# A change to a kernel

A Trainium2 kernel in Tile. Each change is traced through the code before it is run; then its result is given, and at the end why.

## The inputs

From the reference program:

~~~python
D_MODEL = 1024
BATCH = 1
SEQ = 256
DEPTH = 2
GRID_W = 64
CTX_LEN = 256
NORM_EPS = 1e-6
N_MOD = 6
D_RNN = 1024
LRU_HEADS = 16
LRU_BW = D_RNN // LRU_HEADS
LRU_C = 8.0
CONV_W = 4
CONV_LEFT = 2
RET_HEADS = 8
RET_DK = 64
RET_DV = 128
RET_CHUNK = 128
ATT_HEADS = 16
ATT_KV_HEADS = 4
ATT_HD = 64
ATT_WIN = 128
ATT_BLOCK = 128
ROPE_BASE = 10000.0
N_GROUPS = 4
EXPERTS_PER_GROUP = 8
N_EXPERTS = N_GROUPS * EXPERTS_PER_GROUP
TOP_K = 2
D_EXPERT = 512
MOE_BLOCK = 128
N_BRANCHES = 3
IN_SPLITS = (D_RNN, D_RNN, RET_HEADS * RET_DK, RET_HEADS * RET_DK, RET_HEADS * RET_DV,
             RET_HEADS * RET_DV, ATT_HEADS * ATT_HD, ATT_KV_HEADS * ATT_HD, ATT_KV_HEADS * ATT_HD,
             N_BRANCHES * D_MODEL)
D_IN = sum(IN_SPLITS)
CTX_STATE_PARTS = (0, 3, 4, 7, 8)
kernel_name = 'hybrid_lru_retention_swa_hmoe_dit'
~~~

The reference program's inputs, by name, type and shape:

~~~text
x: float32 [1, 256, 1024]
c: float32 [1, 1024]
ctx: float32 [1, 256, 1024]
c_ctx: float32 [1024]
w_mod: float32 [2, 1024, 6144]
b_mod: float32 [2, 6144]
norm1_g: float32 [2, 1024]
norm2_g: float32 [2, 1024]
w_in: float32 [2, 1024, 9728]
lru_conv_w: float32 [2, 4, 1024]
lru_conv_b: float32 [2, 1024]
lru_wa: float32 [2, 2, 16, 64, 64]
lru_ba: float32 [2, 2, 1024]
lru_wx: float32 [2, 2, 16, 64, 64]
lru_bx: float32 [2, 2, 1024]
lru_lambda: float32 [2, 2, 1024]
ret_lambda: float32 [2, 2, 8]
attn_sink: float32 [2, 16]
w_branch_a: float32 [2, 1024, 1024]
w_branch_b: float32 [2, 1024, 1024]
w_branch_c: float32 [2, 1024, 1024]
w_out: float32 [2, 1024, 1024]
router_group_w: float32 [2, 1024, 4]
router_group_b: float32 [2, 4]
router_expert_w: float32 [2, 1024, 32]
router_expert_b: float32 [2, 32]
expert_w_gate: float32 [2, 32, 1024, 512]
expert_w_up: float32 [2, 32, 1024, 512]
expert_w_down: float32 [2, 32, 512, 1024]
final_norm_g: float32 [1024]
~~~

## The kernel

This version passes the check below. Parts that the changes do not touch are left out, as marked.

~~~python
import collections
import math
from contextlib import ExitStack
import numpy as np
import concourse.bass as bass
import concourse.tile as tile
from concourse import mybir
from concourse._compat import with_exitstack
F32 = mybir.dt.float32
F32R = mybir.dt.float32r
I32 = mybir.dt.int32
AF = mybir.ActivationFunctionType
ALU = mybir.AluOpType
AX = mybir.AxisListType
P = 128
D = 1024
KT = D // P
SEG = 256
DEPTH = 2
EPS = 1e-6
D_IN = 9728
C_AX, C_AY, C_BQ, C_BK, C_BV, C_BG, C_CQ, C_CK, C_CV, C_GATE = (
    0, 1024, 2048, 2560, 3072, 4096, 5120, 6144, 6400, 6656)
NE = 32
DE = 512
CAP = 64
NEG = -1e30
RET_ORDER = [[[], [], [], [], ["k0", "q0", "v0", "g0", "v1", "g1", "k1", "q1", "v2", "g2", "v3", "g3"]],
             [["k0"], ["v0"], ["v1"], ["k1"], ["q0", "g0", "g1", "q1", "v2", "g2", "v3", "g3"]]]
RET_ORDER = [[[(s[0], int(s[1])) for s in part] for part in parts] for parts in RET_ORDER]
def _const_table():
    f32 = np.float32
    cols, at = [], {}
    def put(name, a):
        a = np.asarray(a, f32).reshape(P, -1)
        at[name] = (sum(c.shape[1] for c in cols), a.shape[1])
        cols.append(a)
    def inv(dim):
        return (f32(10000.0) ** (-(np.arange(0, dim, 2, dtype=f32) / f32(dim)))).astype(f32)
# ... lines 40 to 43 left out
    base = np.where((dd < 32)[:, None], row[None, :], col[None, :]).astype(f32)
    def rot(half):
        r = np.zeros((P, P), f32)
        for m in range(P):
            if m % (2 * half) < half:
                r[m + half, m] = -1.0
            else:
                r[m - half, m] = 1.0
        return r
    for x, ang, half in (("r", pos[None, :] * inv(64)[dd % 32][:, None], 32),
                         ("a", base * inv(32)[dd % 16][:, None], 16)):
# ... lines 55 to 70 left out
def body(ctx: ExitStack, tc: tile.TileContext, A, cst, at, out):
    nc = tc.nc
    sb = ctx.enter_context(tc.tile_pool(name="sb", bufs=1))
    psp = ctx.enter_context(tc.tile_pool(name="psp", bufs=8, space=bass.MemoryType.PSUM))
    BUFS = {"uT": 4, "yhl": 4, "y32": 2, "mg": 2, "raw": 2, "ws": 6, "dc": 1, "t4": 7, "t2": 11, "da": 1}
    SIZE = {"uT": 2048, "yhl": 2048, "y32": 2048, "mg": 2048, "raw": 2048, "ws": 1024, "dc": 2048, "t4": 1024,
            "t2": 512, "da": 640}
    cnt = [0]
    def T(tag, shape, dt=F32, name=None):
        cnt[0] += 1
        n = int(np.prod(shape[1:]))
        if tag in BUFS:
            assert n <= SIZE[tag], (tag, shape)
            return sb.tile(list(shape), dt, tag=tag, bufs=BUFS[tag], name=f"{name or tag}_{cnt[0]}",
                           padded_shape=[P, *shape[1:]] if shape[0] != P else None)
        return sb.tile(list(shape), dt, tag=tag, name=f"{name or tag}_{cnt[0]}")
    def S(shape, dt=F32, name="sm", bufs=2):
        cnt[0] += 1
        return sb.tile(list(shape), dt, tag=name, bufs=bufs, name=f"{name}_{cnt[0]}")
    def PS(shape, name="ps"):
        cnt[0] += 1
        return psp.tile(list(shape), F32, tag="ps", bufs=8, name=f"{name}_{cnt[0]}")
    act, dve, pool, pe = nc.scalar, nc.vector, nc.gpsimd, nc.tensor
    NCOL, NDR, NDA = cst.shape[1], at["cosa"][0], at["id"][0]
    cs = sb.tile([P, NCOL - NDA], F32, tag="cst", name="cst")
    nc.sync.dma_start(cs, cst[:, NDA:])
    dcs = {}
    def load_tables():
        dcs["r"] = T("dc", [P, NDR], name="dcr")
        nc.sync.dma_start(dcs["r"], cst[:, :NDR])
        dcs["a"] = T("da", [P, at["am"][0] - NDR], name="dca")
        nc.sync.dma_start(dcs["a"], cst[:, NDR:at["am"][0]])
    def load_mask():
        am = T("t2", [P, 2, P], name="am")
        nc.sync.dma_start(am, cst[:, at["am"][0]:NDA].rearrange("p (t n) -> p t n", t=2))
        dve.tensor_copy(amr, am)
    def C(name):
        o, n = at[name]
        if o >= NDA:
            return cs[:, o - NDA:o - NDA + n]
        return dcs["r"][:, o:o + n] if o < NDR else dcs["a"][:, o - NDR:o - NDR + n]
    amr = sb.tile([P, 2, P], F32R, tag="amr", name="amr")
    ident = C("id")
    identr = sb.tile([P, P], F32R, tag="identr", name="identr")
    dve.tensor_copy(identr, ident)
    ones = sb.tile([P, P], F32, tag="ones", name="ones")
    dve.memset(ones, 1.0)
    mhalf = sb.tile([P, 16], F32, tag="mhalf", name="mhalf")
    dve.memset(mhalf, -0.5)
    def rsqrt(dst, src, scale, n):
        pool.tensor_scalar(dst, src, scale, EPS, op0=ALU.mult, op1=ALU.add)
        pool.tensor_tensor(dst, dst, mhalf[:, :n].rearrange("p (a b) -> p a b", b=dst.shape[2])
                           if len(dst.shape) == 3 else mhalf[:, :n], op=ALU.pow)
    hd = tc.dram_tile([SEG, D], F32, name="h_dram")
    def src_rows(L, t):
        if L == 0:
            return A["ctx"][0, t * P:(t + 1) * P] if t < 2 else A["x"][0, (t - 2) * P:(t - 1) * P]
        return hd[(t - 2) * P:(t - 1) * P]
    class Dense:
        def __init__(self, seq):
            self.seq, self.at, self.raws, self.parts = seq, 0, {}, {}
        def load(self, upto):
            for i in range(len(self.raws), min(upto + 1, len(self.seq))):
                w2d, c0 = self.seq[i]
                self.raws[i] = T("raw", [P, 8, 256])
                nc.sync.dma_start(self.raws[i], w2d[:, c0:c0 + 256].rearrange("(k p) n -> p k n", p=P))
        def split(self, upto):
            for i in range(len(self.parts), min(upto + 1, len(self.seq))):
                self.load(i)
                raw, his, los = self.raws[i], [], []
                for kh in range(2):
                    hi = T("ws", [P, 4, 256], F32R, name="whi")
                    lo = T("ws", [P, 4, 256], F32R, name="wlo")
                    act.copy(hi, raw[:, 4 * kh:4 * kh + 4])
                    dve.tensor_sub(lo, raw[:, 4 * kh:4 * kh + 4], hi.bitcast(F32))
                    his.append(hi)
                    los.append(lo)
                self.parts[i] = his, los
        def ahead(self):
            self.load(self.at + 1)
            self.split(self.at)
        def step(self):
            i = self.at
            self.at += 1
            self.split(i)
            self.load(i + 2)
            self.split(i + 1)
            return self.parts[i]
        def T(self, x, n0, n1):
            xhi, xlo = x
            his, los = self.step()
            ps = [PS([P, n1 - n0], "pT") for _ in range(2)]
            for kh in range(2):
                for j in range(2):
                    for k in range(4):
                        kk = 4 * kh + k
                        wh, wl = his[kh][:, k, j * P:(j + 1) * P], los[kh][:, k, j * P:(j + 1) * P]
                        pe.matmul(ps[j], wh, xhi(kk)[:, n0:n1], start=kk == 0, stop=False)
                        pe.matmul(ps[j], wh, xlo(kk)[:, n0:n1], start=False, stop=False)
                        pe.matmul(ps[j], wl, xhi(kk)[:, n0:n1], start=False, stop=kk == 7)
                    tick()
            return ps
# ... lines 173 to 215 left out
    def dense_list(L):
# ... lines 217 to 222 left out
        def br(x, nm):
            return [s for dc in range(4) for s in ((w, C_GATE + D * x + 256 * dc), (A[nm][L], 256 * dc))]
        def cq(g):
            return [(w, C_CQ + 256 * g)]
# ... lines 227 to 229 left out
        return seq + [(A["w_out"][L], 256 * n) for n in range(4)]
    dns = [Dense(dense_list(L)) for L in range(DEPTH)]
    sT = sb.tile([P, 8, 32], F32, tag="sT", name="sT")
    dve.memset(sT, 0.0)
    craw = S([P, 2, 8], name="craw", bufs=1)
    nc.sync.dma_start(craw[:, 0], A["c"].rearrange("b (p k) -> p (b k)", k=8))
# ... lines 236 to 238 left out
    dve.scalar_tensor_tensor(cth, cth, 1.0, craw, op0=ALU.add, op1=ALU.mult)
    dve.tensor_scalar(sT[:, :, 0:2].rearrange("p k m -> p m k"), cth, 0.5, None, op0=ALU.mult)
    hs = {}
    for t in range(4):
        hs[t] = T("t4", [P, D], name="h0")
        nc.sync.dma_start(hs[t], src_rows(0, t))
    def load_mod0(i, half, kq, tag):
        w = T(tag, [P, 4, 512], name="wmod")
        nc.sync.dma_start(w, A["w_mod"][0, :, i * D + 512 * half:i * D + 512 * half + 512]
                          .rearrange("(p k) n -> p k n", k=8)[:, 4 * kq:4 * kq + 4])
        return w
    def load_mod(L, i, kq, tag):
        w = T(tag, [P, 2, D], name="wmod")
        nc.sync.dma_start(w, A["w_mod"][L, :, i * D:(i + 1) * D]
                          .rearrange("(p k) n -> p k n", k=8)[:, 2 * kq:2 * kq + 2])
        return w
    def load_bias(L, i):
        bt = T("t2", [P, SEG], name="bmod")
        pool.memset(bt, 0.0)
        for m in range(2):
            src = A["b_mod"][L, i * D:(i + 1) * D]
            if L == 0 and i < 2:
                nc.sync.dma_start(bt[m::32, :].rearrange("g (h n) -> g h n", h=2),
                                  src.rearrange("(h g n) -> g h n", h=2, g=4))
            else:
                nc.sync.dma_start(bt[m::32, :], src.rearrange("(g n) -> g n", g=4))
        return bt
    wmod, bmod = {}, {}
    rows, lam_all = [T("t2", [96, P], name="rows") for _ in range(DEPTH)], T("t2", [P, 64], name="lam")
    sinkb = sb.tile([P, 32], F32, tag="sinkb", name="sinkb")
    def load_small(n):
        if n == 2:
            for dst, nm in ((lam_all[:, 32:64], "ret_lambda"), (sinkb, "attn_sink")):
                nc.sync.dma_start(dst, bass.AP(tensor=A[nm].tensor, offset=A[nm].offset, ap=[[0, P], [1, 32]]))
            return
        L = 0 if n < 2 else 1
        for o, nr, nm in (((0, 8, "norm1_g"), (8, 32, "lru_conv_w"), (40, 8, "lru_conv_b")) if n == 0 else
                          ((48, 16, "lru_ba"), (64, 16, "lru_bx"), (80, 16, "lru_lambda")) if n == 1 else
                          ((0, 8, "norm1_g"), (8, 32, "lru_conv_w"), (40, 8, "lru_conv_b"), (48, 16, "lru_ba"),
                           (64, 16, "lru_bx"), (80, 16, "lru_lambda"))):
            src = A[nm][L] if len(A[nm].shape) == 2 else A[nm][L].rearrange("j d -> (j d)")
            nc.sync.dma_start(rows[L][o:o + nr, :], src.rearrange("(r c) -> r c", c=P))
    for n, tag in enumerate(["yhl"] * 4 + ["y32"] * 2 + ["mg"] * 2):
        half, i, kq = n // 4, 1 - n // 2 % 2, n % 2
        wmod[i, half, kq] = load_mod0(i, half, kq, tag)
        if n in (0, 2):
            bmod[1 - n // 2] = load_bias(0, 1 - n // 2)
        if n < 4:
            load_small(n)
        if n in (3, 5):
            dns[0].load(n // 2 - 1)
    vec = []
    for L in range(DEPTH):
        ps = PS([P, 96])
        pe.transpose(ps, rows[L], ident[:96, :96])
        vt = sb.tile([P, 96], F32, tag=f"vec{L}", name=f"vec{L}")
        dve.tensor_copy(vt, ps)
        dve.tensor_scalar(vt[:, 48:80], vt[:, 48:80], 0.5, None, op0=ALU.mult)
        dve.tensor_copy(lam_all[:, 16 * L:16 * L + 16], vt[:, 80:96])
        vec.append(vt)
    sp = sb.tile([P, 64], F32, tag="sp", name="sp")
    if True:
        mx, ab, kf, r, e, w = (T("t2", [P, 64], name=f"spx{i}") for i in range(6))
        ki = T("t2", [P, 64], I32, name="spi")
        MAGIC = 12582912.0
        dve.tensor_scalar(mx, lam_all, -1.0, 0.0, op0=ALU.mult, op1=ALU.max)
        dve.scalar_tensor_tensor(ab, lam_all, -1.0, lam_all, op0=ALU.mult, op1=ALU.max)
        dve.tensor_scalar(ab, ab, 87.0, None, op0=ALU.min)
        dve.tensor_scalar(kf, ab, 1.0 / math.log(2.0), MAGIC, op0=ALU.mult, op1=ALU.add)
        dve.tensor_scalar(kf, kf, -MAGIC, None, op0=ALU.add)
        hi = 0.693145751953125
        dve.scalar_tensor_tensor(r, kf, -hi, ab, op0=ALU.mult, op1=ALU.add)
        dve.scalar_tensor_tensor(r, kf, -(math.log(2.0) - hi), r, op0=ALU.mult, op1=ALU.add)
        act.activation(e, r, AF.Exp, scale=-0.25)
        dve.tensor_mul(e, e, e)
        dve.tensor_mul(e, e, e)
        dve.tensor_scalar(ki, kf, -8388608.0, 127 * 8388608.0, op0=ALU.mult, op1=ALU.add)
        dve.tensor_mul(e, e, ki.bitcast(F32))
        dve.tensor_scalar(r, e, 2.0, None, op0=ALU.add)
        dve.reciprocal(r, r)
        dve.tensor_mul(e, e, r)
        dve.tensor_mul(r, e, e)
        dve.tensor_scalar(w, r, 1.0 / 17, None, op0=ALU.mult)
        for n in (15, 13, 11, 9, 7, 5, 3):
            dve.scalar_tensor_tensor(w, w, 1.0 / n, r, op0=ALU.add, op1=ALU.mult)
        dve.scalar_tensor_tensor(w, w, 1.0, e, op0=ALU.add, op1=ALU.mult)
        dve.scalar_tensor_tensor(sp, w, 2.0, mx, op0=ALU.mult, op1=ALU.add)
    spm = sb.tile([P, 2, 32], F32, tag="spm", name="spm")
    dve.tensor_scalar(spm[:, 0], sp[:, :32], -2.0, None, op0=ALU.mult)
    dve.tensor_scalar(spm[:, 1], sp[:, :32], -4.0, None, op0=ALU.mult)
    nsp = sb.tile([P, 32], F32, tag="nsp", name="nsp")
    dve.tensor_scalar(nsp, sp[:, 32:64], -1.0, None, op0=ALU.mult)
    mod_d = [[tc.dram_tile([2, D], F32, name=f"modd{L}_{i}") for i in range(6)] for L in range(DEPTH)]
    modT = [[None] * 6 for _ in range(DEPTH)]
    def mod_vec(L, i):
        ps = PS([P, SEG], "psmod")
        bt = None
        for kq in range(4):
            w = load_mod(L, i, kq, "mg")
            for k in range(2):
                for g in range(4):
                    pe.matmul(ps[32 * g:32 * g + 32], sT[:, 2 * kq + k], w[:, k, g * SEG:(g + 1) * SEG],
                              start=(kq == 0 and k == 0), stop=(kq == 3 and k == 1), tile_position=(0, 32 * g))
            if kq == 2:
                bt = load_bias(L, i)
            yield
        mr = T("t2", [P, SEG], name="modrow")
        dve.tensor_add(mr, ps, bt)
        yield
        if i < 2:
            pt = PS([P, 2, P], "pst")
            for c in range(2):
                pe.transpose(pt[:, c], mr[:, c * P:(c + 1) * P], ident)
            mt = S([P, 2, 4, 2], name=f"modT{i}", bufs=2)
            dve.tensor_copy(mt.rearrange("p m g c -> p c g m"),
                            pt.rearrange("p c (g x) -> p c g x", g=4)[:, :, :, 0:2])
            modT[L][i] = mt.rearrange("p m g c -> p m (g c)")
        else:
            for m in range(2):
                nc.sync.dma_start(mod_d[L][i][m].rearrange("(g n) -> g n", g=4), mr[m::32, :])
        yield
    def mod_half(i, half):
        ps = PS([P, P], "psmod")
        for kq in range(2):
            w = wmod.pop((i, half, kq))
            for k in range(4):
                for g in range(4):
                    pe.matmul(ps[32 * g:32 * g + 32], sT[:, 4 * kq + k], w[:, k, g * P:(g + 1) * P],
                              start=kq + k == 0, stop=kq == 1 and k == 3, tile_position=(0, 32 * g))
        mr = T("t2", [P, P], name="modrow")
        dve.tensor_add(mr, ps, bmod[i][:, half * P:(half + 1) * P])
        pt = PS([P, P], "pst")
        pe.transpose(pt, mr, ident)
        if half == 0:
            modT[0][i] = S([P, 2, 8], name=f"modT{i}", bufs=2)
        dve.tensor_copy(modT[0][i][:, :, 4 * half:4 * half + 4].rearrange("p m g -> p g m"),
                        pt.rearrange("p (g x) -> p g x", g=4)[:, :, 0:2])
    def bcast(dst, dram_row):
        nc.sync.dma_start(dst, bass.AP(tensor=dram_row.tensor, offset=dram_row.offset, ap=[[0, P], [1, D]]))
    soon, pend, fills, ticks, rate = collections.deque(), collections.deque(), [iter(())], [0], [1.0]
    def tick():
        ticks[0] += 1
        while soon:
            soon.popleft()()
        for _ in range(int(ticks[0] * rate[0]) - int((ticks[0] - 1) * rate[0])):
            if pend:
                pend.popleft()()
        if ticks[0] % 4:
            next(fills[0], None)
    def drain():
        while soon:
            soon.popleft()()
        while pend:
            pend.popleft()()
    def staged(units, step):
        rows = collections.defaultdict(list)
        for u, stages in enumerate(units):
            for off, order, fn in stages:
                rows[u * step + off].append((order, u, fn))
        return [[f for _, _, f in sorted(rows[n], key=lambda r: r[:2])] for n in range(min(rows), max(rows) + 1)]
    def push(rows):
        for fs in rows:
            pend.append(lambda fs=fs: [f() for f in fs])
    def split(dst_hi, dst_lo, src):
        act.copy(dst_hi, src)
        dve.tensor_sub(dst_lo, src, dst_hi.bitcast(F32))
    def rope_T(ps, scale, n0, kind, name, then=None, dst=None):
        x = T("t2", [P, 512], name=name) if dst is None else dst
        act.activation(x[:, n0:], ps, AF.Copy, scale=scale)
        def rest():
            pr = PS([P, SEG], "prot")
            pe.matmul(pr, C("rot" + kind), x[:, SEG:], start=True, stop=True)
            tmp = T("t2", [P, SEG], name="rtmp")
            dve.tensor_mul(tmp, pr, C("sin" + kind))
            dve.tensor_mul(x[:, SEG:], x[:, SEG:], C("cos" + kind))
            dve.tensor_add(x[:, SEG:], x[:, SEG:], tmp)
            if then:
                then(x)
        soon.append(rest)
        return x
    def rms_scale(x, junk):
        ss = S([P, 1], name="ss", bufs=4)
        act.activation(junk, x, AF.Square, accum_out=ss)
        rs = S([P, 1], name="rs", bufs=4)
        rsqrt(rs, ss, 1.0 / D, 1)
        return rs
    def norm1(L, hs):
        vt = vec[L]
        xs = {}
        xt = [T("uT", [P, 2, D], name="xn") for _ in range(2)]
        rs = {}
        for t in range(5):
            if t < 4:
                xs[t] = xt[t // 2][:, t % 2]
                rs[t] = rms_scale(hs[t], xs[t])
            if t:
                if (t - 1 < 2) if L else t % 2:
                    act.activation(xs[t - 1], hs[t - 1], AF.Copy, scale=rs[t - 1])
                else:
                    dve.tensor_scalar(xs[t - 1], hs[t - 1], rs[t - 1], None, op0=ALU.mult)
        hi, lo = [], []
        for _ in range(2):
            hi.append(T("uT", [P, 4, 512], F32R, name="uhi"))
            lo.append(T("uT", [P, 4, 512], F32R, name="ulo"))
        us, early = {}, modT[L][0] is None
        pss = [PS([P, 4, P], "psu") for _ in range(8)]
        for t in range(4):
            for k in range(8):
                pe.transpose(pss[k][:, t], xs[t][:, k * P:(k + 1) * P], ident)
        for k in range(8):
            us[k] = pss[k]
            if early:
                us[k] = T("t2", [P, 4, P], name="u")
                (act.copy if k % 2 else dve.tensor_copy)(us[k], pss[k])
        a1 = S([P, 2, 8], name="a1")
        def modulate(half, n):
            if early:
                for i in (1, 0):
                    mod_half(i, half)
            s1, ck = modT[L][0], slice(4 * half, 4 * half + n)
            dve.scalar_tensor_tensor(a1[:, :, ck], modT[L][1][:, :, ck], 1.0, vt[:, None, ck].to_broadcast([P, 2, n]),
                                     op0=ALU.add, op1=ALU.mult)
            for k in range(4 * half, 4 * half + n):
                u = us[k] if early else T("t2", [P, 4, P], name="u")
                act.activation(u[:, 0:2], us[k][:, 0:2], AF.Identity, scale=a1[:, 1, k:k + 1], bias=s1[:, 1, k:k + 1])
                dve.tensor_scalar(u[:, 2:4], us[k][:, 2:4], a1[:, 0, k:k + 1], s1[:, 0, k:k + 1],
                                  op0=ALU.mult, op1=ALU.add)
                split(hi[k // 4][:, k % 4], lo[k // 4][:, k % 4], u.rearrange("p t n -> p (t n)"))
        modulate(0, 4 if early else 8)
        if early:
            dns[0].between = lambda: modulate(1, 4)
        return (lambda k: hi[k // 4][:, k % 4]), (lambda k: lo[k // 4][:, k % 4])
    lru_w = {}
    def load_lru_w(L, c):
        wb = lru_w[L, c] = T("t4", [P, 2, 4, P], name="lruw")
        pool.memset(wb, 0.0)
        for di in range(2):
            for ty, nm in enumerate(("lru_wa", "lru_wx")):
                for par in range(2):
                    nc.sync.dma_start(
                        wb[64 * par:64 * par + 64, :, 2 * di + ty, 64 * par:64 * par + 64],
                        A[nm][L, di, 4 * c + par:4 * c + 4:2].rearrange("k i j -> i k j"))
    def lru(L, dn, u, q0, between):
        vt = vec[L]
        y = [T("y32", [P, 4, 512], name="ya") for _ in range(2)]
        for c in range(4):
            lru_block(L, dn, u, q0, vt, y, c)
            between(c)
        return y
    def lru_block(L, dn, x, q0, vt, y, c):
        wb = lru_w.pop((L, c))
        if c < 3:
            load_lru_w(L, c + 1)
        px, py = dn.first(x) if dn.at == 0 and q0 == 0 else (dn.T(x, 0, 512), None)
        us = []
        for kk in range(2):
            k = 2 * c + kk
            u = T("t2", [P, 2, SEG], name="lu")
            pxv = px[kk].rearrange("p (s n) -> p s n", s=2)
            act.activation(u, pxv, AF.Identity, scale=vt[:, 8 + 16 + k:8 + 16 + k + 1], bias=vt[:, 40 + k:41 + k])
            for j in (0, 1, 3):
                s = j - 2
                a, b = max(0, -s), SEG - max(0, s)
                dve.scalar_tensor_tensor(u[:, :, a:b], pxv[:, :, a + s:b + s], vt[:, 8 + 8 * j + k:9 + 8 * j + k],
                                         u[:, :, a:b], op0=ALU.mult, op1=ALU.add)
            us.append(u.rearrange("p s n -> p (s n)"))
        st = {}
        def gates(kk, di):
            if not st:
                tags = ("yhl", "mg", "mg") if L and c % 2 else ("yhl",) * 3
                st.update((n, T(tag, [P, 4, 512], name="l" + n)) for n, tag in zip("TQG", tags))
            Tt, Q, G = st["T"], st["Q"], st["G"]
            k, i4, uf = 2 * c + kk, 2 * kk + di, us[kk]
            zr, zi = PS([P, 512], "zr"), PS([P, 512], "zi")
            pe.matmul(zr, wb[:, kk, 2 * di], uf, start=True, stop=True)
            pe.matmul(zi, wb[:, kk, 2 * di + 1], uf, start=True, stop=True)
            tr = T("t2", [P, 512], name="tr")
            act.activation(tr, zr, AF.Tanh, scale=0.5, bias=vt[:, 48 + 8 * di + k:49 + 8 * di + k])
            o = 16 * L + 8 * di + k
            act.activation(Tt[:, i4], tr, AF.Tanh, scale=spm[:, 0, o:o + 1], bias=spm[:, 0, o:o + 1])
            act.activation(Q[:, i4], tr, AF.Exp, scale=spm[:, 1, o:o + 1], bias=spm[:, 1, o:o + 1])
            dve.scalar_tensor_tensor(Q[:, i4], Q[:, i4], 1.0, Tt[:, i4], op0=ALU.add, op1=ALU.mult)
            ti = T("t2", [P, 512], name="ti")
            act.activation(ti, zi, AF.Tanh, scale=0.5, bias=vt[:, 64 + 8 * di + k:65 + 8 * di + k])
            dve.scalar_tensor_tensor(G[:, i4], ti, 1.0, uf, op0=ALU.add, op1=ALU.mult)
        py = py or dn.T(x, q0, 512)
# ... lines 525 to 535 left out
        def root():
            act.activation(st["T"], st["T"], AF.Sqrt, scale=-1.0)
# ... lines 538 to 561 left out
    def retention(L, dn, x, q0):
# ... lines 563 to 567 left out
        def table(h):
            of, ob = 16 * L + h, 16 * L + 8 + h
            lgf, spb = nsp[:, of:of + 1], sp[:, 32 + ob:33 + ob]
            tab = H[h]["tab"] = T("t4", [P, 2, 384], name="rtab")
            ta, tb = T("t2", [P, 256], name="rta"), T("t2", [P, 384], name="rtb")
            dve.scalar_tensor_tensor(ta, z[:, 256:512], lgf, mf, op0=ALU.mult, op1=ALU.add)
# ... lines 574 to 583 left out
        def score(h, jt):
            d, r = H[h], slice(64 * (h % 2), 64 * (h % 2) + 64)
            if jt == 0:
                d["sA"] = T("t2" if L else "t4", [P, 2, 512 - q0], name="rsA")
            ps = PS([P, 512], "prs")
            pe.matmul(ps[:, q0:], d["k"][r, jt * P:(jt + 1) * P], d["q"][r, q0:], start=True, stop=True)
            o = P - P * jt
            dve.tensor_mul(d["sA"][:, jt].rearrange("p (s n) -> p s n", n=SEG),
                           ps.rearrange("p (s n) -> p s n", s=2)[:, s0:], d["tab"][:, s0:, o:o + SEG])
        def score_lat(h):
            d, r = H[h], slice(64 * (h % 2), 64 * (h % 2) + 64)
            sB = d["sB"] = T("t2", [P, 2, SEG], name="rsB")
            ps = PS([P, 2, SEG], "prs2")
            for jt in range(2):
                pe.matmul(ps[:, jt], d["k"][r, SEG + jt * P:SEG + (jt + 1) * P], d["q"][r, SEG:], start=True, stop=True)
            for jt in range(2):
                o = P - P * jt
                dve.tensor_mul(sB[:, jt], ps[:, jt], d["tab"][:, 0, o:o + SEG])
        def value(h, ts):
            d, hh = H[h], h % 2
            if "py" not in d:
                d["py"] = PS([P, 4, P], "pry")
            for t in ts:
                ops = [(d["sA"][:, jt, (t - t0) * P:(t - t0 + 1) * P], jt) for jt in range(2)]
                if t >= 2:
                    ops += [(d["sB"][:, jt, (t - 2) * P:(t - 1) * P], 2 + jt) for jt in range(2)]
                for n, (sc, kt) in enumerate(ops):
                    pe.matmul(d["py"][:, t], sc, d["v"][:, kt, hh * P:(hh + 1) * P], start=n == 0, stop=n == len(ops) - 1)
# ... lines 612 to 625 left out
        def put(h):
            d, hh = H[h], h % 2
            if "y" not in st:
                st["y"] = [T("y32", [P, 4, 512], name="yb") for _ in range(2)]
            pt = PS([P, 4, P], "pryT")
            for t in range(t0, 4):
                pe.transpose(pt[:, t], d["sg"][:, t - t0, hh * P:(hh + 1) * P], ident)
            act.activation(st["y"][h // 4][:, h % 4, q0:], pt[:, t0:].rearrange("p t n -> p (t n)"), AF.Copy, scale=0.5)
        groups = [(0, 1), (2,), (3,)] if q0 == 0 else [(2,), (), (3,)]
        rows = staged([[(-1, 9, lambda h=h: table(h)), (0, 0, lambda h=h: score(h, 0)), (1, 0, lambda h=h: score(h, 1)),
# ... lines 636 to 638 left out
        K, Q, V = {}, {}, {}
        def keys(c):
            pk = dn.T(x, 0, 512)
            kt = T("t4", [P, 2, 512], name="rk2") if L else [T("t2", [P, 512], name="rk") for _ in range(2)]
            for i in range(2):
                K[2 * c + i] = rope_T(pk[i], 0.125, 0, "r", "rk", dst=kt[:, i] if L else kt[i])
        def queries(c):
            pq = dn.T(x, q0, 512)
            for i in range(2):
                Q[2 * c + i] = rope_T(pq[i], 1.0, q0, "r", "rq")
        def values(pr):
            V[pr] = T("t4", [P, 4, 256], name="rv")
            for b, ps in enumerate(dn.N(x, 0, 4)):
                act.copy(V[pr][:, 2 * b:2 * b + 2], ps)
        def gates(pr):
            sg = T("t2", [P, 2, 256], name="rg") if L else T("t4", [P, 4, 256], name="rg")
            for b, ps in enumerate(dn.N(x, t0, 4)):
                o = sg[:, 2 * b:2 * b + 2]
                act.activation(o, ps, AF.Tanh, scale=0.5)
                dve.scalar_tensor_tensor(o, o, 1.0, ps, op0=ALU.add, op1=ALU.mult)
            for hh in range(2):
                H[2 * pr + hh].update(k=K[pr], q=Q[pr], v=V[pr], sg=sg)
            n = 6 if pr else 7
            push(rows[:n] if pr < 3 else rows)
            del rows[:n]
        run = {"k": keys, "q": queries, "v": values, "g": gates}
        def early(c):
            for op, i in RET_ORDER[L][c]:
                run[op](i)
        def late(steps):
            for n, (op, i) in enumerate(RET_ORDER[L][4]):
                run[op](i)
                if n == (3 if L else 1):
                    push(steps)
            return st
        return early, late
    def attention(L, dn, x, q0):
        t0 = q0 // P
        pk = dn.T(x, 0, 512)
        ks, ys, Q = [], {}, [None] * 4
        def stack(kr, i):
# ... lines 680 to 682 left out
            else:
                kk = [T("t4", [P, 2, 512], F32R, name="ak2") for _ in range(2)]
            for g in range(2):
                r, o = slice(64 * g, 64 * g + 64), slice(64 - 64 * g, 128 - 64 * g)
# ... lines 687 to 691 left out
        for i in range(2):
            rope_T(pk[i], 1.0, 0, "a", "ak", lambda kr, i=i: stack(kr, i))
        v = T("t4", [P, 4, 256], name="av")
        for b, ps in enumerate(dn.N(x, 0, 4)):
            act.copy(v[:, 2 * b:2 * b + 2], ps)
        def score(d, g, hg, ts):
# ... lines 698 to 701 left out
            for i, t in enumerate(ts):
                o = ps[:, i * n:(i + 1) * n]
                qt = q[:, t * P:(t + 1) * P]
                pe.matmul(o, qt, ks[g][:, 0, :n], start=True, stop=False)
                pe.matmul(o, qt, ks[g][:, 1, :n], start=False, stop=t < 2)
                if t >= 2:
                    m = SEG + P if t == 2 else SEG
                    pe.matmul(o[:, m:m + P], identr, amr[:, t - 2], start=False, stop=True)
            mx, ng, e = (S([P, 2], name=nm, bufs=4) for nm in ("amx", "ang", "aes"))
            d["s"], d["e"] = S([P, 2], name="asum", bufs=4), e
# ... lines 712 to 719 left out
        def scale(d, ts):
            nt, pr, e = len(ts), d["p"], d["e"]
            dve.tensor_add(e[:, :nt], e[:, :nt], d["s"][:, :nt])
            dve.reciprocal(e[:, :nt], e[:, :nt])
            for i in range(nt):
                n = 512 // nt
                dve.tensor_scalar(pr[:, i * n:(i + 1) * n], pr[:, i * n:(i + 1) * n], e[:, i:i + 1], None, op0=ALU.mult)
        def flip(d, on_act):
            pt = PS([P, 4, P], "pat")
            for j in range(4):
                pe.transpose(pt[:, j], d["p"][:, j * P:(j + 1) * P], ident)
            d["pT"] = T("t2", [P, 4, P], name="apT")
            if on_act:
                act.copy(d["pT"], pt)
            else:
                dve.tensor_copy(d["pT"], pt)
        def value(G, pTs, g, hg):
            if hg == 0:
                G["py"] = PS([P, 4, P], "pay")
            nk = len(pTs[0])
            for kt in range(nk):
                for i in range(2):
                    pe.matmul(G["py"][64 * i:64 * i + 64, hg], v[:, kt, g * 64:g * 64 + 64], pTs[i][kt],
                              start=kt == 0, stop=kt == nk - 1, tile_position=(0, 64 * i))
        def put(G, g, s):
            if "y" not in ys:
# ... lines 746 to 757 left out
        def unit(d, g, hg, ts, more):
            units.append([(0, 0, lambda: score(d, g, hg, ts)), (1, 3, lambda: scale(d, ts)),
                          (2, 2, lambda n=len(units): flip(d, n % 2 == 0))] + more)
        for g in range(4):
            for s in range(q0 // SEG, 2):
                G = {}
                for hg in range(4):
                    ds = [{} for _ in range(1 if s == 0 else 2)]
                    def val(G=G, ds=ds, g=g, hg=hg, s=s):
                        value(G, [[ds[0]["pT"][:, 2 * i + kt] for kt in range(2)] for i in range(2)] if s == 0
                              else [[d["pT"][:, kt] for kt in range(4)] for d in ds], g, hg)
# ... lines 769 to 777 left out
        def parts(qr, res):
            q = T("t4", [P, 2, 512], F32R, name="aq2")
            for hh in range(2):
                r, o = slice(64 * hh, 64 * hh + 64), slice(64 - 64 * hh, 128 - 64 * hh)
                act.copy(q[r, hh, q0:], qr[r, q0:])
                dve.tensor_sub(q[o, hh, q0:], qr[r, q0:], q[r, hh, q0:].bitcast(F32))
            res.append(q)
        def query(g):
            pq = dn.T(x, q0, 512)
            Q[g] = []
            for i in range(2):
                rope_T(pq[i], 0.125, q0, "a", "aq", lambda qr: parts(qr, Q[g]))
            push(rows[per * g:per * g + per] if g < 3 else rows[per * g:])
        return ys, query
    def split_y(y, q0, tag="yhl"):
        res = {}
        def part(k):
            if not res.get(k // 4):
                res[k // 4] = [T(tag[k // 4] if isinstance(tag, tuple) else tag, [P, 4, 512], F32R, name="y" + nm)
                               for nm in ("hi", "lo")]
            hi, lo = res[k // 4]
            yy = y() if callable(y) else y
            tc.keep_in_program_order(act.copy(hi[:, k % 4, q0:], yy[k // 4][:, k % 4, q0:]))
            dve.tensor_sub(lo[:, k % 4, q0:], yy[k // 4][:, k % 4, q0:], hi[:, k % 4, q0:].bitcast(F32))
        get = (lambda k: res[k // 4][0][:, k % 4]), (lambda k: res[k // 4][1][:, k % 4])
        return get, [[lambda k=k: part(k), lambda k=k: part(k + 1)] for k in range(0, 8, 2)]
    def gate(dn, u, q0):
        ths = []
        for p in dn.T(u, q0, 512):
            th = T("t2", [P, 512 - q0], name="gth")
            act.activation(th, p, AF.Tanh, scale=0.5)
            ths.append(th)
        return ths
    def product(x, dc, dn, y, ths, q0, mg):
        pb = dn.T(y, q0, 512)
        for j in range(2):
            d = 2 * dc + j
            dst = mg[d // 4][:, d % 4, q0:]
            if x == 0:
                dve.scalar_tensor_tensor(dst, ths[j], 1.0, pb[j], op0=ALU.add, op1=ALU.mult)
            else:
                dve.scalar_tensor_tensor(ths[j], ths[j], 1.0, pb[j], op0=ALU.add, op1=ALU.mult)
                dve.tensor_add(dst, dst, ths[j])
    def out_proj(L, dn, mm, q0, ex):
# ... lines 822 to 825 left out
        a2 = T("mg", [P, 2, D], name="a2")
        g2 = T("t4", [P, D], name="g2")
        bcast(g2, A["norm2_g"][L])
        for m in range(2 if L == 0 else 1):
# ... lines 830 to 832 left out
        for t in range(t0, 4):
            hs[t] = T("t4", [P, D], name="h")
            nc.sync.dma_start(hs[t], src_rows(L, t))
        if L == 0:
            v01 = T("uT", [P, 2, D], name="v01")
            vs = {t: v01[:, t] for t in range(2)}
        vs.update((t, T("t4", [P, D], name="v")) for t in (2, 3))
        for nch in range(4):
            ps = dn.N(mm, t0, 4)
# ... lines 842 to 852 left out
    def onehot(R, qd, NTL):
        OH = T("ws", [P, NTL, 4, CAP], F32R, name="OH")
        dve.tensor_tensor(OH, C("io")[:, None, None, :].to_broadcast([P, NTL, 4, CAP]),
                          R[:, :, 4 * qd:4 * qd + 4].unsqueeze(3).to_broadcast([P, NTL, 4, CAP]), op=ALU.is_equal)
        return OH
    def norm2_router(L, hs, vs, q0, ex):
        t0 = q0 // P
        NTL = 4 - t0
# ... lines 861 to 863 left out
        da = T("da", [P, 288 + 2 * NTL * NE], name="rt")
        wr = da[:, :288].rearrange("p (k n) -> p k n", k=8)
        W, R = (da[:, 288 + i * NTL * NE:288 + (i + 1) * NTL * NE].rearrange("p (t n) -> p t n", t=NTL) for i in range(2))
        nc.sync.dma_start(wr[:, :, 0:4], A["router_group_w"][L].rearrange("(k p) n -> p k n", p=P))
        nc.sync.dma_start(wr[:, :, 4:36], A["router_expert_w"][L].rearrange("(k p) n -> p k n", p=P))
        br = S([P, 36], name="br", bufs=1)
# ... lines 870 to 875 left out
        lg = T("t2", [P, NTL, 36], name="lg")
        junk = T("t4", [P, D], name="junk")
        for t in range(t0, 4):
            rs = rms_scale(hs[t], junk)
            dve.scalar_tensor_tensor(vs[t], vs[t], rs, s2[:, 1 if t < 2 else 0], op0=ALU.mult, op1=ALU.add)
        pl = PS([P, NTL, 36], "plg")
        for tl in range(NTL):
            vT = []
            for kh in range(2):
                ps = PS([P, 4, P], "pvT")
                for k in range(4):
                    kk = 4 * kh + k
                    pe.transpose(ps[:, k], vs[t0 + tl][:, kk * P:(kk + 1) * P], ident)
                vT.append(T("t2", [P, 4, P], name="vT"))
                (dve.tensor_copy if kh and L else act.copy)(vT[kh], ps)
            for k in range(8):
                pe.matmul(pl[:, tl], vT[k // 4][:, k % 4], wr[:, k], start=k == 0, stop=k == 7)
# ... lines 893 to 895 left out
        def t3(n, name, tag=None):
            return T("t2", [P, NTL, n], name=name) if tag else S([P, NTL, n], name=name, bufs=1)
        def first_max(val, n, name):
            mx = t3(1, name + "m")
            dve.tensor_reduce(mx, val, axis=AX.X, op=ALU.max)
            eq = t3(n, name + "e")
            dve.tensor_tensor(eq, val, mx.to_broadcast([P, NTL, n]), op=ALU.is_equal)
            cand = t3(n, name + "c")
            io = C("io")[:, None, :n].to_broadcast([P, NTL, n])
            dve.scalar_tensor_tensor(cand, eq, -1000.0, io, op0=ALU.mult, op1=ALU.add)
            mn = t3(1, name + "n")
            dve.tensor_reduce(mn, cand, axis=AX.X, op=ALU.min)
            dve.tensor_tensor(eq, cand, mn.to_broadcast([P, NTL, n]), op=ALU.is_equal)
            return eq, mx
# ... lines 910 to 925 left out
        M = T("t2", [P, NTL + 1, NE], name="M")
        dve.memset(M[:, NTL], 0.0)
        dve.tensor_add(M[:, :NTL], M1, M2)
        pr = PS([P, NTL + 1, NE], "prk")
        pe.matmul(pr, C("lt"), M, start=True, stop=False)
        for s in range(NTL):
            n = NTL - s
            pe.matmul(pr[:, s + 1:], ones, M[:, s:s + 1].to_broadcast([P, n, NE]), start=False, stop=s == NTL - 1)
        dve.scalar_tensor_tensor(R, pr[:, :NTL], 1.0, M[:, :NTL], op0=ALU.add, op1=ALU.mult)
        OH = onehot(R, 0, NTL)
        RT = T("t2", [NE, NTL, P], F32R, name="RT")
        pt = PS([NE, NTL, P], "pRT")
        for tl in range(NTL):
            pe.transpose(pt[:, tl], R[:, tl], ident)
        act.copy(RT, pt)
        ct = S([P, NE], name="ct", bufs=1)
        dve.tensor_copy(ct, pr[:, NTL])
# ... lines 943 to 973 left out
        V = t3(NE, "V", 1)
# ... lines 975 to 987 left out
        def __init__(self, L, slots, extra):
            self.L, self.slots, self.extra, self.tiles = L, slots, extra, []
            self.seq = [(e0 + g, kind, kh) for e0 in range(0, NE, 2) for kind in ("gate", "up", "down")
                        for kh in range(2) for g in range(2)]
        def tag(self, i):
            n = len(self.slots)
            if i < n:
                return self.slots[i]
            return "mg" if i < n + self.extra else self.slots[(i - self.extra) % n]
        def load(self, n):
            for i in range(len(self.tiles), min(n, len(self.seq))):
                e, kind, kh = self.seq[i]
                src = A["expert_w_" + kind][self.L, e]
                rows = src.shape[0] // 2
                w = T(self.tag(i), [P, rows // P, src.shape[1]], name="we")
                nc.sync.dma_start(w, src[rows * kh:rows * kh + rows].rearrange("(k p) n -> p k n", p=P))
                self.tiles.append(w)
        def pair(self, p):
            self.load(12 * p + 12)
            t = self.tiles[12 * p:12 * p + 12]
            return {(kind, g): t[4 * i + g:4 * i + 4:2] for i, kind in enumerate(("gate", "up", "down"))
                    for g in range(2)}
    def swiglu(pg, pu, wsl, n):
        th = T("t2", [P, DE], name="mth")
        act.activation(th[:n], pg[:n], AF.Tanh, scale=0.5)
        dve.scalar_tensor_tensor(th[:n], th[:n], 1.0, pg[:n], op0=ALU.add, op1=ALU.mult)
        hh = T("t2", [P, DE], name="mh")
        dve.scalar_tensor_tensor(hh[:n], th[:n], wsl[:n], pu[:n], op0=ALU.mult, op1=ALU.mult)
        return hh
    def moe(L, r, ex, hs):
# ... lines 1018 to 1020 left out
        if L:
            m5 = [T("t4", [P, D], name="mod5") for _ in range(NTL // 2)]
            for m in range(NTL // 2):
                bcast(m5[m], mod_d[L][5][m])
        ex.load(12)
        for qd in range(NE // 4):
# ... lines 1027 to 1029 left out
            OH = r["OH"] if qd == 0 else onehot(R, qd, NTL)
# ... lines 1031 to 1046 left out
            for pi in range(2):
# ... lines 1048 to 1056 left out
                sel = S([NE, 2, CAP], F32R, name="sel", bufs=2)
                dve.tensor_copy(sel, ident[:NE, e0:e0 + 2].unsqueeze(2).to_broadcast([NE, 2, CAP]))
                pe.matmul(prb, sel.rearrange("e g s -> e (g s)"), RT.rearrange("e t n -> e (t n)"),
                          start=True, stop=True)
                OHT = T("t2", [P, NTL * P], F32R, name="OHT")
                dve.tensor_scalar(OHT, prb, C("ip"), None, op0=ALU.is_equal)
                last = e0 == NE - 2
                if e0 == NE - 4 and L == 0:
                    m5 = [T("ws", [P, D], name="mod5") for _ in range(NTL // 2)]
                    for m in range(NTL // 2):
# ... lines 1067 to 1074 left out
                for kind in ("gate", "up"):
                    ps = PS([P, DE], "p" + kind)
                    for k in range(8):
                        for g in range(2):
                            o = pi * P + 64 * g
                            pe.matmul(ps[64 * g:64 * g + 64], xT[k // 4][:, k % 4, o:o + 64],
                                      wts[kind, g][k // 4][:, k % 4], start=k == 0, stop=k == 7,
                                      tile_position=(0, 64 * g))
                    pgu[kind] = ps
                hh = swiglu(pgu["gate"], pgu["up"], wsl, P)
# ... lines 1085 to 1118 left out
    def moe_rest(L, r, acc):
        NTL, vh, vl, V12, w12 = r["NTL"], r["vh"], r["vl"], r["V12"], r["w12"]
        base = S([P, 1], name="base", bufs=1)
        dve.memset(base, 0.0)
        nblk = nc.values_load(r["ni"][0:1, 0:1], min_val=0, max_val=NTL * P * 2 // CAP)
        with tc.For_i(0, nblk, 1):
# ... lines 1125 to 1150 left out
            OHT = T("t2", [CAP, NTL, P], F32R, name="xOHT")
# ... lines 1152 to 1199 left out
    def mod_steps():
        for L, i in [(0, 2), (0, 4), (0, 3), (0, 5)] + [(1, i) for i in range(6)]:
            yield from mod_vec(L, i)
    fills[0] = mod_steps()
    for L in range(DEPTH):
# ... lines 1205 to 1212 left out
        early, late = retention(L, dn, u, q0)
# ... lines 1214 to 1217 left out
        for _ in fills[0]:
            pass
        mg = [T("mg", [P, 4, 512], name="mg") for _ in range(2)]
# ... lines 1221 to 1262 left out
_INS = ['x', 'c', 'ctx', 'c_ctx', 'w_mod', 'b_mod', 'norm1_g', 'norm2_g', 'w_in', 'lru_conv_w', 'lru_conv_b',
# ... lines 1264 to 1266 left out
def kernel(**inputs):
# ... lines 1268 to 1274 left out
    for name in _INS:
        a = _np.ascontiguousarray(inputs[name])
        arrays[f"in_{name}_dram"] = a
        aps[name] = nc.dram_tensor(f"in_{name}_dram", a.shape, _mybir.dt.from_np(a.dtype), kind="ExternalInput").ap()
    table, at = _const_table()
    arrays["in_const_dram"] = table
    cst = nc.dram_tensor("in_const_dram", table.shape, _mybir.dt.from_np(table.dtype), kind="ExternalInput").ap()
    out = nc.dram_tensor("out_0_dram", (1, SEG, D), F32, kind="ExternalOutput").ap()
# ... lines 1283 to 1287 left out
~~~

## The check

Each version is built for the chip and then run in the instruction-level simulator with its race detector on. The run must end, and the outputs must be finite and agree with the reference within bounds. A version can fail by a data race, a semaphore race, a deadlock, NaN or inf, wrong values, a read of memory that it has not written, or a refusal by the build. The simulator fills memory that was never written with NaN and refuses most reads of bytes that still belong to an earlier tile. Tile gives a tile its slot at its first write; tiles of one tag take their slots in the order in which the code first writes them, while other ready work may be reordered; a deadlock over slots is found when the kernel is built.

## Change 1, to the kernel above

~~~diff
--- before.py
+++ after.py
@@ -288,7 +288,7 @@
         if n in (3, 5):
             dns[0].load(n // 2 - 1)
     vec = []
-    for L in range(DEPTH):
+    def vectors(L):
         ps = PS([P, 96])
         pe.transpose(ps, rows[L], ident[:96, :96])
         vt = sb.tile([P, 96], F32, tag=f"vec{L}", name=f"vec{L}")
@@ -297,7 +297,9 @@
         dve.tensor_copy(lam_all[:, 16 * L:16 * L + 16], vt[:, 80:96])
         vec.append(vt)
     sp = sb.tile([P, 64], F32, tag="sp", name="sp")
-    if True:
+    spm = sb.tile([P, 2, 32], F32, tag="spm", name="spm")
+    nsp = sb.tile([P, 32], F32, tag="nsp", name="nsp")
+    def softplus():
         mx, ab, kf, r, e, w = (T("t2", [P, 64], name=f"spx{i}") for i in range(6))
         ki = T("t2", [P, 64], I32, name="spi")
         MAGIC = 12582912.0
@@ -323,11 +325,9 @@
             dve.scalar_tensor_tensor(w, w, 1.0 / n, r, op0=ALU.add, op1=ALU.mult)
         dve.scalar_tensor_tensor(w, w, 1.0, e, op0=ALU.add, op1=ALU.mult)
         dve.scalar_tensor_tensor(sp, w, 2.0, mx, op0=ALU.mult, op1=ALU.add)
-    spm = sb.tile([P, 2, 32], F32, tag="spm", name="spm")
-    dve.tensor_scalar(spm[:, 0], sp[:, :32], -2.0, None, op0=ALU.mult)
-    dve.tensor_scalar(spm[:, 1], sp[:, :32], -4.0, None, op0=ALU.mult)
-    nsp = sb.tile([P, 32], F32, tag="nsp", name="nsp")
-    dve.tensor_scalar(nsp, sp[:, 32:64], -1.0, None, op0=ALU.mult)
+        dve.tensor_scalar(spm[:, 0], sp[:, :32], -2.0, None, op0=ALU.mult)
+        dve.tensor_scalar(spm[:, 1], sp[:, :32], -4.0, None, op0=ALU.mult)
+        dve.tensor_scalar(nsp, sp[:, 32:64], -1.0, None, op0=ALU.mult)
     mod_d = [[tc.dram_tile([2, D], F32, name=f"modd{L}_{i}") for i in range(6)] for L in range(DEPTH)]
     modT = [[None] * 6 for _ in range(DEPTH)]
     def mod_vec(L, i):
@@ -357,22 +357,24 @@
             for m in range(2):
                 nc.sync.dma_start(mod_d[L][i][m].rearrange("(g n) -> g n", g=4), mr[m::32, :])
         yield
-    def mod_half(i, half):
-        ps = PS([P, P], "psmod")
-        for kq in range(2):
-            w = wmod.pop((i, half, kq))
-            for k in range(4):
-                for g in range(4):
-                    pe.matmul(ps[32 * g:32 * g + 32], sT[:, 4 * kq + k], w[:, k, g * P:(g + 1) * P],
-                              start=kq + k == 0, stop=kq == 1 and k == 3, tile_position=(0, 32 * g))
-        mr = T("t2", [P, P], name="modrow")
-        dve.tensor_add(mr, ps, bmod[i][:, half * P:(half + 1) * P])
-        pt = PS([P, P], "pst")
-        pe.transpose(pt, mr, ident)
-        if half == 0:
-            modT[0][i] = S([P, 2, 8], name=f"modT{i}", bufs=2)
-        dve.tensor_copy(modT[0][i][:, :, 4 * half:4 * half + 4].rearrange("p m g -> p g m"),
-                        pt.rearrange("p (g x) -> p g x", g=4)[:, :, 0:2])
+    def mod_half(half):
+        pss = [PS([P, P], "psmod") for _ in range(2)]
+        for i in (1, 0):
+            for kq in range(2):
+                w = wmod.pop((i, half, kq))
+                for k in range(4):
+                    for g in range(4):
+                        pe.matmul(pss[i][32 * g:32 * g + 32], sT[:, 4 * kq + k], w[:, k, g * P:(g + 1) * P],
+                                  start=kq + k == 0, stop=kq == 1 and k == 3, tile_position=(0, 32 * g))
+        for i in (1, 0):
+            mr = T("t2", [P, P], name="modrow")
+            dve.tensor_add(mr, pss[i], bmod[i][:, half * P:(half + 1) * P])
+            pt = PS([P, P], "pst")
+            pe.transpose(pt, mr, ident)
+            if half == 0:
+                modT[0][i] = S([P, 2, 8], name=f"modT{i}", bufs=2)
+            dve.tensor_copy(modT[0][i][:, :, 4 * half:4 * half + 4].rearrange("p m g -> p g m"),
+                            pt.rearrange("p (g x) -> p g x", g=4)[:, :, 0:2])
     def bcast(dst, dram_row):
         nc.sync.dma_start(dst, bass.AP(tensor=dram_row.tensor, offset=dram_row.offset, ap=[[0, P], [1, D]]))
     soon, pend, fills, ticks, rate = collections.deque(), collections.deque(), [iter(())], [0], [1.0]
@@ -423,7 +425,6 @@
         rsqrt(rs, ss, 1.0 / D, 1)
         return rs
     def norm1(L, hs):
-        vt = vec[L]
         xs = {}
         xt = [T("uT", [P, 2, D], name="xn") for _ in range(2)]
         rs = {}
@@ -450,11 +451,13 @@
             if early:
                 us[k] = T("t2", [P, 4, P], name="u")
                 (act.copy if k % 2 else dve.tensor_copy)(us[k], pss[k])
+        if early:
+            vectors(0)
+        vt = vec[L]
         a1 = S([P, 2, 8], name="a1")
         def modulate(half, n):
             if early:
-                for i in (1, 0):
-                    mod_half(i, half)
+                mod_half(half)
             s1, ck = modT[L][0], slice(4 * half, 4 * half + n)
             dve.scalar_tensor_tensor(a1[:, :, ck], modT[L][1][:, :, ck], 1.0, vt[:, None, ck].to_broadcast([P, 2, n]),
                                      op0=ALU.add, op1=ALU.mult)
@@ -467,6 +470,8 @@
         modulate(0, 4 if early else 8)
         if early:
             dns[0].between = lambda: modulate(1, 4)
+            vectors(1)
+            softplus()
         return (lambda k: hi[k // 4][:, k % 4]), (lambda k: lo[k // 4][:, k % 4])
     lru_w = {}
     def load_lru_w(L, c):
~~~

### Trace

1. The hunks, in the diff's order.
 - The loop over `rows[L]` becomes `vectors(L)`: one `ps` tile, tag `vec{L}`, and a read of `rows[L]` (tag `t2`) with a write into `lam_all` (tag `t2`).
 - The `if True:` block becomes `softplus()`: six `spx` tiles and one `spi` tile, all `t2`. `spm` and `nsp` are allocated before it, and their writes move inside it.
 - `mod_half(i, half)` becomes `mod_half(half)`: two `psmod` banks are filled first, then two rounds of `modrow` (`t2`), `pst` (`ps`) and `modT`.
 - `vt = vec[L]` in `norm1` moves below the copies of `us`, after a new `vectors(0)`.
 - `modulate` calls `mod_half(half)`.
 - `vectors(1)` and `softplus()` run after `modulate(0, 4)`.

2. Names and moved reads. `vec` is appended by `vectors(0)` before `vt = vec[L]` for L = 0. `vectors(1)` appends index 1 inside the same call of `norm1`, so L = 1 finds it. `modulate(0, 4)` reads `vt[:, None, ck]`, columns 0 to 3, which `dve.tensor_copy(vt, ps)` writes. `sp`, `spm` and `nsp` are written before `norm1(0)` returns, while `gates` and `table` read them in `lru` and `retention`, which take its result. No read precedes its writer.

3. New operands. `pss[i]` takes the same matmul shapes as `ps` did, at `tile_position=(0, 32 * g)`, with output partitions 32g to 32g+31. `start` is true once per bank and quadrant: at kq = 0, k = 0, with g picking the quadrant. The Trainium skill's PSUM page says that a `first_mm` matmul clears bits over one bank times the quadrants it writes. The two groups sit in two separate tiles, so neither clears the other's bits. `pss` inside `mod_half` is local and does not shadow the one in `norm1`.

4. PSUM banks. `norm1` fills 8 `ps` tiles, which is all of `bufs=8`. The ninth, from `vectors(0)`, needs one back. With `early`, `us[0]` is copied out of `pss[0]` and nothing later reads `pss[0]`, because `us[k]` is rebound to the SBUF tile. So that bank returns. By themselves the PSUM banks close.

5. The tag `t2`, with `"t2": 11`. Which of its tiles are live when `norm1(0)` starts? First writes on the printed lines before it:
 - `bmod[1]` at n = 0, by `pool.memset(bt, 0.0)`;
 - `rows[0]` at n = 0, by `load_small(0)`;
 - `bmod[0]` and `lam_all` at n = 2, the latter by the DMA to `lam_all[:, 32:64]`;
 - `rows[1]` at n = 3, by `load_small(3)`.
 That is 5 tiles. `sinkb`, `vt` and `sp` have tags of their own.

6. The count before the change, as a control. `rows[0]` and `rows[1]` were released after their transposes, and `lam_all` after the softplus, all ahead of `norm1`. At `modulate(0, 4)` the live tiles were 2 `bmod` + 8 `u` = 10, plus one `modrow` at a time = 11. That fits the 11 slots exactly, with none to spare.

7. The count after the change. Do `rows[1]` and `lam_all` stay live past the `u` tiles? The last reader of `rows[1]` is `pe.transpose(ps, rows[L], ident[:96, :96])` in `vectors(1)`. The last readers of `lam_all` are the first lines of `softplus`, which write `mx` and `ab`. Both calls come after `modulate(0, 4)` in the code.

8. The slots by hand. 5 are held. `us[0]` to `us[5]` take 6 more, so all 11 are taken. `us[6]` needs a release. `vectors(0)` is written later, but its transpose needs only `rows[0]` and a bank, and the copy of `us[0]` has freed one. Other ready work may be reordered, so it can run; `rows[0]` is released and `us[6]` takes its slot.

9. `us[7]` then needs another slot. The holders are `bmod[1]`, `bmod[0]`, `lam_all`, `rows[1]` and `us[0]` to `us[6]`, which is 11. Each is checked for a possible release.
 - `us[0]` to `us[3]`: the last reader is the `split` in `modulate(0, 4)`, behind `a1`, behind `modT`, behind `dve.tensor_add(mr, pss[i], ...)`. `mr` is a `t2` tile first written after `us[7]`, so it waits for `us[7]`.
 - `us[4]` to `us[6]`: read in `modulate(1, 4)`, later still.
 - `bmod[0]` and `bmod[1]`: read again for half 1, by an add into a later `modrow`.
 - `lam_all`: its readers write `mx` and `ab`, `t2` tiles that follow `us[7]` in order.
 - `rows[1]`: its transpose writes a `ps` tile that comes after both `pst` tiles of `mod_half(0)`, and `pst` is first written by `pe.transpose(pt, mr, ident)`, which needs `mr`.
 Every release lies behind `us[7]`.

10. Could a looser order save it? Suppose the transpose in `vectors(1)` were let ahead of the `pst` tiles. `rows[1]` would then be released and `us[7]` would take its slot. The first `modrow` would still find 2 + 8 + `lam_all` = 11 tiles holding 11 slots. `lam_all` would wait for the readers that write `mx`, a `t2` tile ordered after `modrow`, and the `u` tiles would wait for `modT`, which needs `modrow`. The need is 12 tiles against 11 slots, so the cycle remains.

11. Could left-out lines change the count? The lines around the call of `norm1` are not shown. They could only add `t2` tiles or leave them as counted, since they cannot release `rows[1]` or `lam_all`, whose readers sit inside `norm1`. `first`, which presumably calls `between`, comes after `norm1` returns.

12. Weighing. The names, the accumulation flags and the PSUM banks close. The `t2` slots do not: `us[7]`, or at the latest the first `modrow`, waits for a slot that only work behind it can release, on every schedule. A deadlock over slots is found when the kernel is built, so it would be met before any value or race. The forecast is a deadlock.

Verdict before the run: it deadlocks (chance of passing: 4 in 100).

### Result

The version deadlocked.

~~~text
DeadlockException: Deadlock detected!
Tile base_3430_18193 (needed by I-18194, InstMemset from kernel.py::1127) is waiting for a slot of tag 'base' of pool 'sb' (bufs=1); all of that tag's slots are held by base_1699_9371.
Tile sel_1469_8370 (needed by I-8371, InstTensorCopy from kernel.py::1063) is waiting for a slot of tag 'sel' of pool 'sb' (bufs=2); all of that tag's slots are held by sel_1402_8036, sel_1427_8154.
Tile u_52_245 (needed by I-246, InstTensorCopy from kernel.py::453) is waiting for a slot of tag 't2' of pool 'sb' (bufs=11); all of that tag's slots are held by bmod_11_96, bmod_14_110, lam_9_92, rows_8_91, u_45_231, u_46_233, u_47_235, u_48_237, u_49_239, u_50_241, u_51_243.
Tile whi_96_612 (needed by I-614, InstTensorCopy from kernel.py::183) is waiting for a slot of tag 'ws' of pool 'sb' (bufs=6); all of that tag's slots are held by whi_81_414, whi_83_442, whi_91_563, wlo_82_415, wlo_84_443, wlo_92_564.
Tile wmod_94_580 (needed by I-581, InstDMACopy from kernel.py::252) is waiting for a slot of tag 'mg' of pool 'sb' (bufs=2); all of that tag's slots are held by wmod_20_132, wmod_21_134.
Tile raw_101_656 (needed by I-657, InstDMACopy from kernel.py::136) is waiting for a slot of tag 'raw' of pool 'sb' (bufs=2); all of that tag's slots are held by raw_100_654, raw_19_130.
Tile rt_1315_7693 (needed by I-7694, InstDMACopy from kernel.py::872) is waiting for a slot of tag 'da' of pool 'sb' (bufs=1); all of that tag's slots are held by dca_73_396.
Tile br_3091_16859 (needed by I-16860, InstDMACopy from kernel.py::877) is waiting for a slot of tag 'br' of pool 'sb' (bufs=1); all of that tag's slots are held by br_1316_7696.
If the tiles on a line above must be live at the same time, raise bufs= for their tag or give some of them another tag.
  line 1288, in kernel: with _tile.TileContext(nc) as tc:
~~~

## Trying a fix

Steps 9 and 10 found this fault: `u_52` is `us[7]`, and the eleven `t2` holders are two `bmod`, `lam_9`, `rows_8` and seven `u`. A repair must take `rows[1]` and `lam_all` out of `t2`; `t4` has three slots beyond the four `h0` tiles, without enlarging SBUF.

~~~diff
--- before.py
+++ after.py
@@ -265,5 +265,5 @@
         return bt
     wmod, bmod = {}, {}
-    rows, lam_all = [T("t2", [96, P], name="rows") for _ in range(DEPTH)], T("t2", [P, 64], name="lam")
+    rows, lam_all = [T("t4", [96, P], name="rows") for _ in range(DEPTH)], T("t4", [P, 64], name="lam")
     sinkb = sb.tile([P, 32], F32, tag="sinkb", name="sinkb")
     def load_small(n):
~~~

`t2` now peaks at two `bmod`, eight `u` and one `modrow`, 11 of 11. In `softplus`, two `bmod` and `us[4]` to `us[7]` leave five slots, and at most five of its seven tiles are live. In `t4`, four `h0` plus three make 7; any `lruw` can wait for an `h0`, which `norm1` frees without `t4`. The remaining risk is the left-out `first`, where two `psmod` banks are now open together. A pass is likely. Chance of passing: 85 in 100.

The patched version passed the check.

The run confirms that moving both `rows` tiles and `lam_all` to `t4` cures the fault for the check; the patched version was not run on a chip. The "must" of the try was too strong: enough slots in `t2`, or an order that releases both tiles ahead of the `u` tiles, would break the cycle too. The whole change stays, and no order is added. Given up are three `t4` slots until the late readers have run. That `first` holds both `psmod` banks open, and that an `lruw` may wait for an `h0`, were guesses at left-out lines, which a pass alone does not confirm.

## Why change 1 failed

The check gives the rule that decides the case: tiles of one tag are first written in code order. A `t2` tile held for a reader that comes later in the code is therefore unsafe if that reader, or work it needs, must first write a `t2` tile behind the waiting one, and no other slot can come free for the waiting one.

Before the change the transposes and the softplus stood ahead of `norm1`, so `rows` and `lam_all` had returned their slots before any `u` was written.

On a chip. The build stops while the instructions are being ordered, so no program exists and nothing reaches a chip.

The trace in hindsight. The forecast of a deadlock was right. Steps 7 and 9 decided it and hold: the late readers keep both tiles, and step 9's list of holders is the one that the build printed. Step 8 also holds, since `rows[0]` is not among the holders.

Step 10's looser order was not run; its count of 12 tiles against 11 slots stands. The patched version takes `lam_all` out of that count, which had already let `rows[1]` go, and the `rows` tiles out of `t2`, and passes. Step 11 rests on left-out lines and presumes that `first` calls `between`. The deadlock shows that nothing left out loosened the cycle, but not who calls `between`.

To carry over. When a block is moved behind a group of tiles that share its tag, count the slots still held by the inputs that block alone releases together with those of the group and of all other tiles of the tag that are live then. If they exceed the slots of the tag, check whether the block, or work it needs, has first writes in that tag that come after the tiles that wait.
